# A change to a kernel

A Trainium2 kernel in Tile. Each change is traced through the code before it is run; then its result is given, and at the end why.

## The inputs

From the reference program:

~~~python
D_MODEL = 1024
BATCH = 1
SEQ = 1024
DEPTH = 2
GRID_W = 64
CTX_LEN = 256
N_MIXERS = 2
HEAD_DIM = 64
NORM_EPS = 1e-6
ATTN_SCALE = HEAD_DIM ** -0.5
A_HEADS = 16
A_KV_HEADS = 4
A_GROUP = A_HEADS // A_KV_HEADS
A_WIDTH = A_HEADS * HEAD_DIM
A_KV_WIDTH = A_KV_HEADS * HEAD_DIM
A_IN = 2 * A_WIDTH + 2 * A_KV_WIDTH
ROPE_THETA = 10000.0
ROPE_AXIS_DIM = HEAD_DIM // 2
ROPE_HALF = ROPE_AXIS_DIM // 2
Q_BLOCK = 128
B_HEADS = 16
B_WIDTH = B_HEADS * HEAD_DIM
B_IN = 4 * B_WIDTH
WIN_R = 8
WIN_C = 16
N_A_LAYERS = (DEPTH + N_MIXERS - 1) // N_MIXERS
N_B_LAYERS = DEPTH // N_MIXERS
kernel_name = "hybrid_gqa_natten_prefix_dit"
_drawn_inputs = setup_inputs
def setup_inputs(seed: int = 0) -> dict:
    key = jax.random.key(seed)
    ks = jax.random.split(key, 20)
    f32 = jnp.float32
    d = D_MODEL
    nrm = lambda k, shp, s: (jax.random.normal(k, shp, f32) * s)
    return {
        "x": nrm(ks[0], (BATCH, SEQ, d), 1.0),
        "c": nrm(ks[1], (BATCH, d), 1.0),
        "ctx": nrm(ks[2], (BATCH, CTX_LEN, d), 1.0),
        "c_ctx": nrm(ks[3], (d,), 1.0),
        "norm_g": 1.0 + nrm(ks[4], (DEPTH, d), 0.02),
        "w_mod": nrm(ks[5], (DEPTH, d, 3 * d), 0.5 * d ** -0.5),
        "b_mod": nrm(ks[6], (DEPTH, 3 * d), 0.01),
        "a_w_in": nrm(ks[7], (N_A_LAYERS, d, A_IN), d ** -0.5),
        "a_q_norm_g": 1.0 + nrm(ks[8], (N_A_LAYERS, HEAD_DIM), 0.02),
        "a_k_norm_g": 1.0 + nrm(ks[9], (N_A_LAYERS, HEAD_DIM), 0.02),
        "a_w_out": nrm(ks[10], (N_A_LAYERS, A_WIDTH, d), A_WIDTH ** -0.5),
        "b_w_in": nrm(ks[11], (N_B_LAYERS, d, B_IN), d ** -0.5),
        "b_rpb": nrm(ks[12], (N_B_LAYERS, B_HEADS, 2 * WIN_R - 1, 2 * WIN_C - 1), 0.02),
        "b_w_out": nrm(ks[13], (N_B_LAYERS, B_WIDTH, d), B_WIDTH ** -0.5),
        "final_norm_g": 1.0 + nrm(ks[14], (d,), 0.02),
    }
def setup_inputs(seed=0):
    import zlib
    import numpy as np
    out = dict(_drawn_inputs(seed))
    spreads = {}
    factors = {'ctx': 3.171,
     'norm_g': 8.0,
     'b_mod': 8.0,
     'a_q_norm_g': 8.0,
     'a_k_norm_g': 8.0,
     'b_rpb': 59.029,
     'final_norm_g': 8.337}
    for name, (base, spread) in spreads.items():
        noise = np.random.default_rng([zlib.crc32(name.encode()), seed]).standard_normal(out[name].shape)
        drawn = base * np.exp(spread * noise) if base else spread * noise
        out[name] = __import__('jax').numpy.asarray(drawn.astype(out[name].dtype))
    for name, factor in factors.items():
        out[name] = (out[name] * factor).astype(out[name].dtype)
    return out
~~~

## The kernel

This version passes the check below. Parts that the changes do not touch are left out, as marked.

~~~python
from contextlib import ExitStack
import numpy as np
import concourse.bass as bass
import concourse.tile as tile
from concourse import mybir
from concourse.masks import make_identity
from concourse._compat import with_exitstack
F32 = mybir.dt.float32
F16 = mybir.dt.float16
BF16 = mybir.dt.bfloat16
AF = mybir.ActivationFunctionType
ALU = mybir.AluOpType
AX = mybir.AxisListType
PSUM = bass.MemoryType.PSUM
DRAM = bass.MemoryType.DRAM
P = 128
D = 1024
KT = D // P
NX = 8
NC = 2
NT = NX + NC
TOK = NT * P
HD = 64
NH = 16
NKV = 4
EPS = 1e-6
WS = 32.0
# ... lines 28 to 33 stand in the diff
        it = min(live, key=lambda e: e[1] + e[2] * e[3])
        try:
            c = next(it[0])
            it[3] += c
            yield c
        except StopIteration:
            live.remove(it)
def once(f):
    f()
    yield 1.0
def run_all(g):
    for _ in g:
# ... lines 46 to 52 stand in the diff
    com = ctx.enter_context(tc.tile_pool(name="com", bufs=2))
    dram = ctx.enter_context(tc.tile_pool(name="dram", bufs=1, space=DRAM))
    psum = ctx.enter_context(tc.tile_pool(name="psum", bufs=2, space=PSUM))
    def ps_pj(name, dt=F32, shape=(P, 512)):
        return psum.tile(list(shape), dt, name=name, tag="pj", bufs=2)
    def ps_mx(name, dt=F32, shape=(P, 512)):
        return psum.tile(list(shape), dt, name=name, tag="mx", bufs=2)
    def ps_st(name):
        return psum.tile([P, 512], F32, name=name, tag="st", bufs=2)
    def ps_pv(name):
        return psum.tile([P, 4, 65], F32, name=name, tag="pv", bufs=2)
    start_order = ExitStack()
    start_order.enter_context(tc.manual_schedule(engines={mybir.EngineType.SP}))
    idf = main.tile([P, P], F32, name="idf")
    make_identity(nc, idf)
    id16 = main.tile([P, P], F16, name="id16")
# ... lines 69 to 72 left out
    S.dma_start(cct, cc)
    cth = main.tile([P, 2 * KT], F32, name="cth")
    S.activation(cth, cct, AF.Tanh, scale=0.5)
    s2 = main.tile([P, KT, 32], F32, name="s2")
    G.memset(s2, 0.0)
    V.scalar_tensor_tensor(s2[:, :, 0:2], cth.rearrange("p (a b) -> p a b", b=2), 1.0,
                           cct.rearrange("p (a b) -> p a b", b=2), op0=ALU.add, op1=ALU.mult)
    sel = main.tile([P, 2], F32, name="sel")
    S.dma_start(sel, sel_c)
    ng = main.tile([P, 2, KT], F32, name="ng")
    S.dma_start(ng, norm_g)
    bsc = main.tile([P, 2, 2, KT], F32, name="bsc")
    S.dma_start(bsc, b_cols)
    gb = main.tile([P, 2, KT], F32, name="gb")
    V.scalar_tensor_tensor(gb.rearrange("p a b -> p (a b)"), bsc[:, 1].rearrange("p a b -> p (a b)"), 1.0,
                           ng.rearrange("p a b -> p (a b)"), op0=ALU.add, op1=ALU.mult)
# ... lines 89 to 92 left out
    gate_d = dram.tile([2, 2, D], F32, name="gate_d")
    def mod_cols(l, kt, pool=None):
        if pool is not None:
# ... lines 96 to 102 left out
        else:
            tiles = []
            for j in range(KT // 2):
                st = com.tile([P, 2, 2, P], F32, name=f"wm{l}{kt}{j}", tag="stage", bufs=4)
# ... lines 107 to 110 left out
        ps = (ps_mx if l == 0 else ps_pj)(f"pm{l}{kt}", shape=(P, 2, P))
# ... lines 112 to 121 left out
    def mod_gates(l):
        ps = ps_pj(f"pmg{l}")
        for step in range(KT // 2):
            for j in range(4):
                kt, n = 2 * step + j // 2, j % 2
                st = com.tile([P, 512], F32, name=f"wg{l}{step}{j}", tag="stage", bufs=4)
# ... lines 128 to 139 left out
    def rstd_from(pool, ss, n, mul, add, tag):
        ms = pool.tile([P, 8], F32, name="ms_" + tag, tag="ms" + tag, bufs=2)
        V.tensor_scalar(ms[:, 0:n], ss, mul, add, op0=ALU.mult, op1=ALU.add)
        rs = pool.tile([P, 8], F32, name="rs_" + tag, tag="rs" + tag, bufs=2)
        G.tensor_tensor(rs[:, 0:n], ms[:, 0:n], mhalf[:, 0:n], op=ALU.pow)
        return rs
    def ln_tile(pool, xt, l, s, hi, lo, c0, nm):
        jk = pool.tile([P, D], BF16, name="xj" + nm, tag="xj", bufs=1)
        ss = pool.tile([P, 1], F32, name="lss" + nm, tag="lss", bufs=2)
        S.activation(jk, xt, AF.Square, accum_out=ss)
        rs = rstd_from(pool, ss, 1, 1.0 / D, EPS, "ln")
        V.tensor_scalar_mul(xt, xt, rs[:, 0:1])
        for hf in range(2):
# ... lines 153 to 166 left out
        st = com.tile([P, 512], F32, name="ws" + nm, tag="stage", bufs=4)
# ... lines 168 to 170 left out
        S.activation(h, st, AF.Copy, scale=WS)
        V.scalar_tensor_tensor(o, st, WS, h, op0=ALU.mult, op1=ALU.subtract)
# ... lines 173 to 175 left out
        for kt in range(KT):
# ... lines 177 to 193 left out
    k1 = ap.tile([P, NKV, TOK], F16, name="k1")
    k2 = ap.tile([P, NKV, TOK], F16, name="k2")
    v1 = ap.tile([P, NT, NKV, 129], F16, name="v1")
# ... lines 197 to 211 left out
        G.tensor_tensor(sq, qn, qn, op=ALU.mult)
        ss = pool.tile([P, 4], F32, name="qss" + nm, tag="qss", bufs=2)
        V.tensor_reduce(ss, sq, axis=AX.X, op=ALU.add)
        rs = rstd_from(pool, ss, n, 1.0 / HD, EPS * WS * WS, "q")
# ... lines 216 to 239 left out
    lp = lpool.enter_context(tc.tile_pool(name="lpool", bufs=1))
# ... lines 241 to 269 left out
        xt = xstage[t // 4][:, t % 4] if t < NX else lp.tile([P, D], F32, name=f"xt{t}", tag="xt", bufs=2)
        DM.dma_start(xt, x[t * P:(t + 1) * P, :] if t < NX else cx[(t - NX) * P:(t - NX + 1) * P, :])
        jk = lp.tile([P, D], BF16, name=f"xj{t}", tag="xj", bufs=1)
        ss = lp.tile([P, 1], F32, name=f"xss{t}", tag="lss", bufs=2)
        S.activation(jk, xt, AF.Square, accum_out=ss)
        rs = rstd_from(lp, ss, 1, 1.0 / D, EPS, "ln")
# ... lines 276 to 279 left out
        ps = ps_pj(f"pl{t0}{kt}", shape=(P, n, P))
# ... lines 281 to 292 left out
        vv = ps[:, 256:512].rearrange("p (h d) -> p h d", d=HD)
# ... lines 294 to 306 left out
        return psum.tile([P, 512], F32, name=f"pkv{t}", tag=tag, bufs=2)
# ... lines 308 to 311 left out
    for kt in range(KT):
# ... lines 313 to 330 left out
    for kt in range(KT):
# ... lines 332 to 335 left out
    hold = {}
# ... lines 337 to 346 left out
        for kt in range(KT):
# ... lines 348 to 356 left out
    aq = apool2.enter_context(tc.tile_pool(name="aq", bufs=2))
    NPAIR = NH // 2
# ... lines 359 to 362 left out
    def a_proj(u, at):
        q16s = {}
        def mm(b):
# ... lines 366 to 370 left out
                    aq.tile([P, n, 2, P], F16, name=f"{w}{u}{pt_}", tag=f"{w}{pt_}", bufs=2) for w in ("q1", "q2")
# ... lines 372 to 374 left out
            ps = ps_pj(f"pa{u}{b}", shape=(P, 2, 2, P))
# ... lines 376 to 392 left out
        def post(b):
            q1, q2 = pairs[(u, b // 2)][0:2]
# ... lines 395 to 399 left out
        def mgen(b):
            q1, _, _, mxs = pairs[(u, b // 2)]
            g = u // 2
            for i in range(2):
                if b < NX // 2:
                    for t in (2 * (b % 2), 2 * (b % 2) + 1):
                        for ch in range(2):
                            pm = ps_mx(f"pm{u}{b}{i}{t}{ch}")
# ... lines 408 to 411 left out
                pm = ps_mx(f"pmc{u}{b}{i}", shape=(P, 2, 256))
                t0 = 2 * (b % 2)
# ... lines 414 to 418 left out
        def rows(pt_):
            q2, mxs = pairs[(u, pt_)][1], pairs[(u, pt_)][3]
            n = PTN[pt_]
            for i in range(2):
                if pt_ < 2:
                    mx = aq.tile([P, 4], F32, name=f"mx{u}{pt_}{i}", tag="mxa", bufs=2)
                    V.tensor_reduce(mx, mxs[i], axis=AX.X, op=ALU.max)
                else:
                    mx = mxs[i][:, :, 2]
                nm16 = aq.tile([P, 4], F16, name=f"nm{u}{pt_}{i}", tag="nm", bufs=2)
                V.tensor_scalar(nm16[:, 0:n], mx[:, 0:n], -1.0, CSH, op0=ALU.mult, op1=ALU.add)
                put_rows(nm16, [q2[64:65, :, i, :]], n, f"{u}{pt_}{i}")
                yield 200
        items = []
        for b in range(NT // 2):
# ... lines 434 to 439 left out
            items.append((mm(b), v, v + w, 5120))
            items.append((post(b), vp, vp + 0.01, 220))
            items.append((mgen(b), vm, vm + mw, m))
            if b in (1, 3, 4):
                items.append((rows(b // 2), vm + mw + 0.01, vm + mw + 0.02, 400))
        return items
    def put_rows(nm16, dst, ntile, nm):
        for k, d in enumerate(dst):
            n = min(4, ntile - 4 * k)
            pr = ps_mx(f"pr{nm}{k}")
            for j in range(n):
                T.matmul(pr[64:65, j * P:(j + 1) * P], nm16[:, 4 * k + j:4 * k + j + 1], id16, start=True, stop=True)
            S.copy(d, pr[64:65, 0:n * P].rearrange("p (t q) -> p t q", q=P))
    def o_evict(pool, pv, og, n, sz, t0, i, nm):
        rs = pool.tile([P, 4], F32, name="ors" + nm, tag="ors", bufs=2)
        V.reciprocal(rs[:, 0:n], pv[:, 0:n, 64])
        for t in range(n):
            V.scalar_tensor_tensor(og[:, t, i * HD:(i + 1) * HD], pv[:, t, 0:HD], rs[:, t:t + 1],
                                   sz[:, t0 + t, i * HD:(i + 1) * HD], op0=ALU.mult, op1=ALU.mult)
    nsplit = [0]
    def p_split(hi, lo, p32, every=7):
        nsplit[0] += 1
        eng = V if nsplit[0] % every == 0 else G
        eng.tensor_tensor(lo, p32, hi, op=ALU.subtract)
    def pv_mm(pv, hi, lo, v, n, first, last):
        for t in range(n):
            c = slice(t * P, (t + 1) * P)
            T.matmul(pv[:, t, :], hi[:, c], v[:, 0:65], start=first and t == 0, stop=False)
            T.matmul(pv[:, t, 0:HD], hi[:, c], v[:, 65:129], start=False, stop=False)
            T.matmul(pv[:, t, :], lo[:, c], v[:, 0:65], start=False, stop=last and t == n - 1)
# ... lines 470 to 478 stand in the diff
                                       src[:, 0:n].rearrange("p t f -> p (t f)"))
            return
        po = psum.tile([P, 4, P], F32, name="po" + nm, tag="pv", bufs=2)
        for t in range(n):
            T.transpose(po[:, t, :], og[:, t, :], idf)
        pf = po[:, 0:n].rearrange("p t q -> p (t q)")
        S.copy(hi[:, u, c], pf)
        V.tensor_tensor(lo[:, u, c], pf, hi[:, u, c], op=ALU.subtract)
    og_t = {}
    def a_att(u, pt_):
        q1, q2, sz, _ = pairs[(u, pt_)]
        g = u // 2
        n = PTN[pt_]
        pend = []
        def flush(lag):
            while len(pend) > lag:
                pend.pop(0)()
        def p_tiles(st, nm):
            ph = aq.tile([P, 512], F16, name="ph" + nm, tag="ph", bufs=5)
            S.activation(ph, st, AF.Exp)
            p32 = aq.tile([P, 512], F32, name="pf" + nm, tag="pf", bufs=3)
            S.activation(p32, st, AF.Exp)
            pl = aq.tile([P, 512], F16, name="pl" + nm, tag="pl", bufs=5)
            p_split(ph, pl, p32, 6)
            return ph, pl
        og = aq.tile([P, 4, P], F32, name=f"og{u}{pt_}", tag="og", bufs=2)
        for i in range(2):
            pvs = ps_pv(f"pv{u}{i}{pt_}")
            if pt_ < 2:
                for kt in range(NT):
                    st = ps_st(f"st{u}{i}{pt_}{kt}")
                    kc = slice(kt * P, (kt + 1) * P)
                    so = st.rearrange("p (t q) -> p t q", q=P)
                    T.matmul(so, k1[:, g, kc], q1[:, :, i, :], start=True, stop=False)
                    T.matmul(so, k2[0:65, g, kc], q2[0:65, :, i, :], start=False, stop=True)
                    ph, pl = p_tiles(st, f"{u}{i}{pt_}{kt}")
                    pend.append(lambda pvs=pvs, ph=ph, pl=pl, kt=kt: pv_mm(
                        pvs, ph, pl, v1[:, kt, g, :], 4, kt == 0, kt == NT - 1))
                    flush(3)
                    yield 800
            else:
                st = ps_st(f"stc{u}{i}")
                for j in range(2):
                    kc = slice((NX + j) * P, (NX + j + 1) * P)
                    o = st[:, j * 256:(j + 1) * 256].rearrange("p (t q) -> p t q", q=P)
                    T.matmul(o, k1[:, g, kc], q1[:, :, i, :], start=True, stop=False)
                    T.matmul(o, k2[0:65, g, kc], q2[0:65, :, i, :], start=False, stop=True)
                ph, pl = p_tiles(st, f"c{u}{i}")
# ... lines 527 to 532 left out
            def fin(pvs=pvs, i=i):
                o_evict(aq, pvs, og, n, sz, 0, i, f"{u}{i}{pt_}")
                if i == 1:
                    if pt_ < 2:
                        o_out(aq, og, 4, o_hi, o_lo, u, pt_ * 512, f"{u}{pt_}")
                    else:
                        o_out(aq, og, 2, oc_hi, oc_lo, u, 0, f"{u}c")
# ... lines 540 to 546 left out
        for hf in range(2):
# ... lines 548 to 556 left out
    items = a_proj(0, -first)
# ... lines 558 to 567 left out
    for kt in range(KT):
        v = 2.1 + 0.5 * kt + (0.0 if kt % 2 == 0 else -0.1)
        items.append((once(lambda kt=kt: mod_cols(1, kt)), v, v + 0.01, 1))
# ... lines 571 to 578 left out
    def a_out(t, halves=(0, 1), tag="st"):
        op = ops["op"]
        s = 0 if t < NX else 1
        if gts.get("s") != s:
            gts["s"], gts["t"] = s, op.tile([P, D], F32, name=f"gt{t}", tag="gt", bufs=1)
            DM.dma_start(gts["t"], gate_d[0, s:s + 1, :].broadcast_to([P, D]))
        if t not in x1s:
            x1s[t] = op.tile([P, D], F32, name=f"x1{t}", tag="x1", bufs=4)
            DM.dma_start(x1s[t], x[t * P:(t + 1) * P, :] if t < NX else cx[(t - NX) * P:(t - NX + 1) * P, :])
        x1 = x1s[t]
        oh, ol = (o_hi, o_lo) if t < NX else (oc_hi, oc_lo)
        c = slice(t * P, (t + 1) * P) if t < NX else slice((t - NX) * P, (t - NX + 1) * P)
        for hf in halves:
            ps = psum.tile([P, 512], F32, name=f"poa{t}{hf}", tag=tag, bufs=2)
            hc = slice(hf * 512, (hf + 1) * 512)
            w = wout["a"][hf]
            n = 0
            for kt in range(KT):
                for a, b in ((0, 0), (0, 1), (1, 0)):
                    T.matmul(ps, (oh, ol)[a][:, kt, c], w[b][:, kt, :], start=n == 0, stop=n == 3 * KT - 1)
                    n += 1
                yield 640
            tm = op.tile([P, 512], F32, name=f"tm{t}{hf}", tag="tm", bufs=2)
            V.tensor_tensor(tm, ps, gts["t"][:, hc], op=ALU.mult)
            G.tensor_tensor(x1[:, hc], x1[:, hc], tm, op=ALU.add)
        if t < NX and halves[-1] == 1:
            DM.dma_start(x1_d[t * P:(t + 1) * P, :], x1)
    items.append((load_wout(a_w_out, "a"), 7.3, 7.47, 1600))
    items.append((once(open_out), 7.36, 7.37, 1))
    OV, OW = 7.4, 0.12
    for hf in range(2):
        for t in range(4):
            v = OV + OW * (4 * hf + t)
            items.append((a_out(t, (hf,), tag="pj"), v, v + OW, 5120))
    run_all(timeline(items))
    apool2.close()
    apool.close()
    bpool = ctx.enter_context(tc.tile_pool(name="bpool", bufs=1))
    hb_hi = bpool.tile([P, KT, TOK], F16, name="hb_hi")
    hb_lo = bpool.tile([P, KT, TOK], F16, name="hb_lo")
    tc.swap_default_side()
    lnpool = ExitStack()
    lnp = lnpool.enter_context(tc.tile_pool(name="lnpool", bufs=1))
    tc.swap_default_side()
    def b_ln(t):
        yield from ln_tile(lnp, x1s[t], 1, 0 if t < NX else 1, hb_hi, hb_lo, t * P, f"b{t}")
# ... lines 625 to 652 stand in the diff
        for kt in range(KT):
            def src(st, kt=kt):
                a = b_w_in[kt * P:(kt + 1) * P, u * P:u * P + 1]
                DM.dma_start(st.rearrange("p (r c) -> p r c", c=P),
                             bass.AP(a.tensor, a.offset, [[4 * D, P], [D, 4], [1, P]]))
            load_w(wb[u], src, kt, 1, 512, f"b{u}{kt}")
            yield 1.0
# ... lines 660 to 673 stand in the diff
            for kt in range(KT):
                for a, b in ((0, 0), (0, 1), (1, 0)):
                    T.matmul(ps[:, 0:n], wt[a][:, kt, which * P:(which + 1) * P], hb[b][:, kt, c0:c0 + n],
                             start=m == 0, stop=m == 3 * KT - 1)
                    m += 1
# ... lines 679 to 700 stand in the diff
                t = 2 * b + j
                m = 0
                for kt in range(KT):
                    for a, w in ((0, 0), (0, 1), (1, 0)):
                        if b < NX // 2:
                            T.matmul(ps[:, :, j, :], hb[a][:, kt, t * P:(t + 1) * P], wt[w][:, kt, 256:512],
                                     start=m == 0, stop=m == 3 * KT - 1)
                        else:
                            T.matmul(ps[:, 0, j, :], hb[a][:, kt, t * P:(t + 1) * P], wt[w][:, kt, 256:384],
                                     start=m == 0, stop=m == 3 * KT - 1)
                        m += 1
                        if m % 3 == 0:
                            yield 320
# ... lines 714 to 833 stand in the diff
            if step[0] == "l":
                yield from b_ln(t)
            else:
                for hf in ((0, 1) if len(step) == 2 else (int(step[2]),)):
                    run_all(a_out(t, (hf,), "pv" if (t + hf) % 2 else "st"))
                    yield 5120
    run_all(steps("l0 o8 l1 o9 l2 o4 l3 l8 o50 l9 o60 l4 o70"))
    items = [(steps("o51 o61 l5 o71 l6 l7"), 0, 0.8, 5120 * 3 + 450 * 6), (b_load(0), 0.05, 0.6, 8),
             (b_qk(0), 0.82, 1.8, 23040)]
    run_all(timeline(items))
    lnpool.close()
    opool.close()
    ypool.close()
    tc.swap_default_side()
# ... lines 848 to 875 stand in the diff
    fin_c = {}
    def b_out(t, tag):
        if not fin_c:
            fin_c["g1"] = bq.tile([P, D], F32, name="g1", tag="sz")
            DM.dma_start(fin_c["g1"], gate_d[1, 0:1, :].broadcast_to([P, D]))
            fin_c["fg"] = bq.tile([P, D], F32, name="fg", tag="q1")
# ... lines 882 to 889 stand in the diff
        for hf in range(2):
            ps = psum.tile([P, 512], F32, name=f"pob{t}{hf}", tag=tag, bufs=2)
            hc = slice(hf * 512, (hf + 1) * 512)
            n = 0
            for kt in range(KT):
                for a, b in ((0, 0), (0, 1), (1, 0)):
                    T.matmul(ps, (ob_hi, ob_lo)[a][:, kt, c], wout["b"][hf][b][:, kt, :], start=n == 0,
                             stop=n == 3 * KT - 1)
                    n += 1
# ... lines 899 to 913 stand in the diff
def _tables():
    idx = np.arange(GW * GR)
    col, row = idx // GR, idx % GR
    inv = (np.float32(10000.0) ** (-np.arange(0, 32, 2, dtype=np.float32) / np.float32(32))).astype(np.float32)
    ang = np.stack([row.astype(np.float32)[:, None] * inv, col.astype(np.float32)[:, None] * inv], 1)
    cos, sin = np.cos(ang), np.sin(ang)
    c64 = np.stack([cos, cos], 2).reshape(-1, HD)
    s64 = np.stack([sin, -sin], 2).reshape(-1, HD)
    lay = lambda a: np.ascontiguousarray(a.reshape(NX, P, HD).transpose(1, 0, 2)).astype(np.float32)
    p = np.arange(P)
    c_, r_ = p // GR, p % GR
    r0 = np.clip(r_ - 4, 0, 8)
    rowok = (r_[None, :] >= r0[:, None]) & (r_[None, :] < r0[:, None] + 8)
    lt = c_[None, :] < c_[:, None]
    q = np.zeros((P, 5, P), bool)
    q[:, 0] = rowok
    q[:, 1] = rowok & ~lt
# ... lines 931 to 952 stand in the diff
        "cx": i["ctx"][0],
        "cc": np.stack([i["c"][0], i["c_ctx"]], -1).reshape(KT, P, 2).transpose(1, 0, 2).reshape(P, 2 * KT),
        "norm_g": i["norm_g"].reshape(2, KT, P).transpose(2, 0, 1),
        "b_cols": i["b_mod"][:, 0:2 * D].reshape(2, 2, KT, P).transpose(3, 1, 0, 2),
        "sel_c": (np.arange(P)[:, None] % 32 == np.arange(2)[None, :]).astype(np.float32),
        "w_mod": i["w_mod"],
        "b_mod": i["b_mod"],
        "a_w_in": i["a_w_in"][0],
        "a_qg": i["a_q_norm_g"],
        "a_kg": i["a_k_norm_g"],
# ... lines 963 to 975 stand in the diff
    for name, a in arrs.items():
        a = np.ascontiguousarray(a)
        arrays[f"in_{name}"] = a
        args.append(nc.dram_tensor(f"in_{name}", a.shape, _mybir.dt.from_np(a.dtype), kind="ExternalInput").ap())
    args.append(nc.dram_tensor("out_0", (GR * GW, D), _mybir.dt.float32, kind="ExternalOutput").ap())
    with _tile.TileContext(nc, schedule_with_timeline_sim=True) as tc:
        trunk_kernel(tc, *args)
    r = _run(nc, [arrays], core_ids=[0])
    o = np.asarray(r.results[0]["out_0"])
    return np.ascontiguousarray(o.reshape(GW, GR, D).transpose(1, 0, 2)).reshape(1, GR * GW, D)
~~~

## The check

Each version is built for the chip and then run in the instruction-level simulator with its race detector on. The run must end, and the outputs must be finite and agree with the reference within bounds. A version can fail by a data race, a semaphore race, a deadlock, NaN or inf, wrong values, a read of memory that it has not written, or a refusal by the build. The simulator fills memory that was never written with NaN and refuses most reads of bytes that still belong to an earlier tile. Tile gives a tile its slot at its first write; tiles of one tag take their slots in the order in which the code first writes them, while other ready work may be reordered; a deadlock over slots is found when the kernel is built. The race detector takes semaphore waits and drains, with what follows from them, as order. Queue order serves between TensorE's matmuls and transposes, except in the row-tile case below; on another engine it does not order a compute instruction's write after an earlier compute instruction's read, whatever the distance. It also counts as data races, when nothing orders them, two engines on one PSUM bank and 32-partition quadrant, reads included; two matmuls from different row tiles of one tiling mode into one bank and quadrant; and two Pool instructions in which different Q7 cores both read or both write the same 16 partitions, the cores being counted from each operand's start partition. A wait on an engine's compute instruction covers its earlier compute instructions. Most reads of SBUF or PSUM bytes last written under another tensor's name are refused, padding included.

## Change 1, to the kernel above

~~~diff
--- before.py
+++ after.py
@@ -28,6 +28,8 @@
 CSH = 3.0
 NEG = -1.0e30
 GW, GR = 64, 16
+BEV, BLAG = 3, 2
+BP0, BP1 = -0.05, 0.92
 def timeline(items):
     live = [[g, float(a), (float(b) - a) / tot, 0.0] for g, a, b, tot in items]
     while live:
@@ -46,7 +48,7 @@
         pass
 @with_exitstack
 def trunk_kernel(ctx, tc, x, cx, cc, norm_g, b_cols, sel_c, w_mod, b_mod, a_w_in, a_qg, a_kg, a_w_out,
-                 b_w_in, rpb, rpbf, b_w_out, fin_g, cos_t, sin_t, mask_q, mask_k, out):
+                 b_w_in, rpb, b_w_out, fin_g, cos_t, sin_t, mask_q, out):
     nc = tc.nc
     V, S, G, T, DM = nc.vector, nc.scalar, nc.gpsimd, nc.tensor, nc.sync
     main = ctx.enter_context(tc.tile_pool(name="main", bufs=1))
@@ -470,9 +472,9 @@
     def o_out(pool, og, n, hi, lo, u, c0, nm):
         c = slice(c0, c0 + n * P)
         if u < NPAIR - 1:
-            oh = pool.tile([P, 4, P], F16, name="oh" + nm, tag="oh" if pool is aq else "ch", bufs=1 if pool is aq else 2)
+            oh = pool.tile([P, 4, P], F16, name="oh" + nm, tag="oh", bufs=1)
             S.copy(oh[:, 0:n], og[:, 0:n])
-            ol = pool.tile([P, 4, P], F16, name="ol" + nm, tag="ol" if pool is aq else "cl", bufs=1 if pool is aq else 2)
+            ol = pool.tile([P, 4, P], F16, name="ol" + nm, tag="ol", bufs=1)
             V.tensor_tensor(ol[:, 0:n], og[:, 0:n], oh[:, 0:n], op=ALU.subtract)
             for dst, src in ((hi, oh), (lo, ol)):
                 DM.dma_start_transpose(dst[:, u, c].rearrange("p (t q) -> p t q", q=P),
@@ -625,28 +627,24 @@
     bq = ctx.enter_context(tc.tile_pool(name="bq", bufs=2))
     ob_hi = main.tile([P, KT, NX * P], F16, name="ob_hi", tag="Y0")
     ob_lo = main.tile([P, KT, NX * P], F16, name="ob_lo", tag="Y1")
-    toe = []
-    for nm, src in (("q", rpb), ("k", rpbf)):
-        td = dram.tile([GR, NH, 31, GR], F32, name="toe" + nm)
-        with tc.issue_after(hold["dma"]):
-            for r in range(GR):
-                a = bass.AP(src.tensor, src.offset + 15 - r, [[31 * 31, NH], [31, 31], [1, GR]])
-                DM.dma_start(td[r], a)
-        toe.append(td)
+    toe = dram.tile([GR, NH, 31, GR], F32, name="toe")
+    with tc.issue_after(hold["dma"]):
+        for r in range(GR):
+            a = bass.AP(rpb.tensor, rpb.offset + 15 - r, [[31 * 31, NH], [31, 31], [1, GR]])
+            DM.dma_start(toe[r], a)
     bpairs = {}
     tabs = {}
     hb = (hb_hi, hb_lo)
-    def b_table(h, w):
-        td, mk_, nm = ((toe[0], mq, "q"), (toe[1], mk, "k"))[w]
-        tb = bl.tile([P, 5, P], F32, name=f"tb{nm}{h}", tag="tb" + nm, bufs=2)
-        tabs[(h, w)] = tb
+    def b_table(h):
+        tb = bl.tile([P, 5, P], F32, name=f"tb{h}", tag="tb", bufs=2)
+        tabs[h] = tb
         flat = tb[:, 1:4].rearrange("p a b -> p (a b)")
         for c in range(8):
             DM.dma_start(flat[c * GR:(c + 1) * GR, :],
-                         td[:, h].rearrange("r e k -> r (e k)")[:, (7 - c) * GR:(7 - c) * GR + 384])
-        G.tensor_tensor(tb[:, 0], tb[:, 1], mk_[:, 0], op=ALU.add)
-        G.tensor_tensor(tb[:, 4], tb[:, 3], mk_[:, 4], op=ALU.add)
-        G.tensor_tensor(tb[:, 1:4], tb[:, 1:4], mk_[:, 1:4], op=ALU.add)
+                         toe[:, h].rearrange("r e k -> r (e k)")[:, (7 - c) * GR:(7 - c) * GR + 384])
+        G.tensor_tensor(tb[:, 0], tb[:, 1], mq[:, 0], op=ALU.add)
+        G.tensor_tensor(tb[:, 4], tb[:, 3], mq[:, 4], op=ALU.add)
+        G.tensor_tensor(tb[:, 1:4], tb[:, 1:4], mq[:, 1:4], op=ALU.add)
     wb = {}
     def b_load(u):
         wb[u] = x_pair(u % 2, f"wb{u}")
@@ -660,14 +658,11 @@
     def b_qk(u):
         wt = wb[u]
         q1 = bq.tile([P, 2, NX * P], F16, name=f"bq1{u}", tag="q1")
-        q2 = bq.tile([P, 2, NX * P], F16, name=f"bq2{u}", tag="q2")
         k1_ = bq.tile([P, 2, TOK], F16, name=f"bk1{u}", tag="k1")
-        k2_ = bq.tile([P, 2, TOK], F16, name=f"bk2{u}", tag="k2")
-        v1_ = bq.tile([P, NT, 2, 129], F16, name=f"bv1{u}", tag="v1")
+        k2_ = bq.tile([P, TOK], F16, name=f"bk2{u}", tag="k2")
+        v1_ = bq.tile([P, NT, 2, P], F16, name=f"bv1{u}", tag="v1")
         sz = bq.tile([P, NX, P], F32, name=f"bsz{u}", tag="sz")
-        bpairs[u] = (q1, q2, k1_, k2_, v1_, sz)
-        G.memset(k2_[64:65], 1.0)
-        G.memset(v1_[:, :, :, 64:65], 2.0 * WS * WS)
+        bpairs[u] = (q1, k1_, k2_, v1_, sz)
         for which, c0, n in ((0, 0, 512), (1, 0, 512), (1, 1024, 256), (0, 512, 512), (1, 512, 512)):
             ps = ps_pj(f"pb{u}{which}{c0}")
             m = 0
@@ -679,22 +674,21 @@
                     if m % 3 == 0:
                         yield 640 * n / 512
             for i in range(2):
-                src = ps[i * 64:(i + 1) * 64, 0:n]
+                own, oth = slice(i * 64, i * 64 + 64), slice(64 - i * 64, 128 - i * 64)
+                src = ps[own, 0:n]
                 cs = slice(c0, c0 + n)
                 if which == 0:
                     sc = HD ** -0.5 / WS
-                    S.activation(q1[0:64, i, cs], src, AF.Copy, scale=sc)
-                    V.scalar_tensor_tensor(q1[64:128, i, cs], src, sc, q1[0:64, i, cs], op0=ALU.mult,
+                    S.activation(q1[own, i, cs], src, AF.Copy, scale=sc)
+                    V.scalar_tensor_tensor(q1[oth, i, cs], src, sc, q1[own, i, cs], op0=ALU.mult, op1=ALU.subtract)
+                else:
+                    S.activation(k1_[own, i, cs], src, AF.Copy, scale=1.0 / WS)
+                    V.scalar_tensor_tensor(k2_[own, cs], src, 1.0 / WS, k1_[own, i, cs], op0=ALU.mult,
                                            op1=ALU.subtract)
-                    V.tensor_copy(q2[0:64, i, cs], q1[0:64, i, cs])
-                else:
-                    S.activation(k1_[0:64, i, cs], src, AF.Copy, scale=1.0 / WS)
-                    V.scalar_tensor_tensor(k2_[0:64, i, cs], src, 1.0 / WS, k1_[0:64, i, cs], op0=ALU.mult,
-                                           op1=ALU.subtract)
-                    V.tensor_copy(k1_[64:128, i, cs], k1_[0:64, i, cs])
+                    V.tensor_copy(k1_[oth, i, cs], k1_[own, i, cs])
     def b_vz(u):
         wt = wb[u]
-        v1_, sz = bpairs[u][4:6]
+        v1_, sz = bpairs[u][3:5]
         for b in range(NT // 2):
             ps = ps_pj(f"pvz{u}{b}", shape=(P, 2, 2, P))
             for j in range(2):
@@ -714,120 +708,102 @@
             for j in range(2):
                 vv = ps[:, 0, j].rearrange("p (h d) -> p h d", d=HD)
                 S.copy(v1_[:, 2 * b + j, :, 0:HD], vv)
-                V.tensor_tensor(v1_[:, 2 * b + j, :, 65:129], vv, v1_[:, 2 * b + j, :, 0:HD], op=ALU.subtract)
+                V.tensor_tensor(v1_[:, 2 * b + j, :, HD:P], vv, v1_[:, 2 * b + j, :, 0:HD], op=ALU.subtract)
             if b < NX // 2:
                 th = bq.tile([P, 2 * P], F32, name=f"bth{u}{b}", tag="th", bufs=1)
                 zf = ps[:, 1].rearrange("p t f -> p (t f)")
                 S.activation(th, zf, AF.Tanh, scale=0.5 / WS)
                 V.scalar_tensor_tensor(sz[:, 2 * b:2 * b + 2].rearrange("p t f -> p (t f)"), th, 1.0, zf,
                                        op0=ALU.add, op1=ALU.mult)
-    def b_max(u, i):
-        q1, q2, k1_, k2_, v1_, sz = bpairs[u]
-        tq = tabs[(2 * u + i, 0)]
-        mn = bl.tile([P, NX], F32, name=f"bmn{u}{i}", tag="bmn", bufs=2)
-        mc = bl.tile([P, NX], F32, name=f"bmc{u}{i}", tag="bmc", bufs=2)
-        for t in range(NX):
-            lo_, hi_ = max(0, t - 1), min(NX, t + 2)
-            n = hi_ - lo_
-            pm = ps_mx(f"bpm{u}{i}{t}", shape=(P, 4, P))
-            T.matmul(pm[:, 0:n].rearrange("p a b -> p (a b)"), q1[0:64, i, t * P:(t + 1) * P],
-                     k1_[0:64, i, lo_ * P:hi_ * P], start=True, stop=True)
-            tsel = tq[:, 2:5:2] if t == 0 else (tq[:, 0:3:2] if t == NX - 1 else tq[:, 1:4])
-            jk = bl.tile([P, 3, P], BF16, name=f"jk{u}{i}{t}", tag="jk", bufs=1)
-            V.tensor_tensor_reduce(jk[:, 0:n], pm[:, 0:n], tsel, op0=ALU.add, op1=ALU.max, scale=1.0,
-                                   scalar=-3.0e38, accum_out=mn[:, t:t + 1])
-            yield 170
-            if t % 2:
-                pm = ps_mx(f"bpc{u}{i}{t}", shape=(P, 2, 256))
-                for j in range(2):
-                    T.matmul(pm[:, j, :], q1[0:64, i, (t - 1 + j) * P:(t + j) * P], k1_[0:64, i, NX * P:TOK],
-                             start=True, stop=True)
-                V.tensor_reduce(mc[:, t - 1:t + 1], pm, axis=AX.X, op=ALU.max)
-                yield 220
-        V.tensor_tensor(mn, mn, mc, op=ALU.max)
-        nm16 = bl.tile([P, NX], F16, name=f"bnm{u}{i}", tag="bnm", bufs=2)
-        V.tensor_scalar(nm16, mn, -1.0, CSH, op0=ALU.mult, op1=ALU.add)
-        put_rows(nm16, [q2[64:65, i, c * 512:(c + 1) * 512].rearrange("p (t q) -> p t q", q=P) for c in range(2)], NX,
-                 f"b{u}{i}")
-        yield 300
-    def b_att(u, i, halves=(0, 1)):
-        q1, q2, k1_, k2_, v1_, sz = bpairs[u]
-        tk = tabs[(2 * u + i, 1)]
+    def b_att(u):
+        q1, k1_, k2_, v1_, sz = bpairs[u]
         pend = []
         def flush(lag):
             while len(pend) > lag:
                 pend.pop(0)()
-        def s_block(kt, qc, n, nm):
-            st = ps_st(nm)
-            kc = slice(kt * P, (kt + 1) * P)
-            T.matmul(st[:, 0:n], k1_[:, i, kc], q1[:, i, qc], start=True, stop=False)
-            T.matmul(st[:, 0:n], k2_[0:65, i, kc], q2[0:65, i, qc], start=False, stop=True)
-            return st
-        pn = {}
-        for hf in halves:
-            pvs = ps_pv(f"bpv{u}{i}{hf}")
-            if i == 0:
-                og_t[hf] = bl.tile([P, 4, P], F32, name=f"bog{u}{hf}", tag=f"og{hf}", bufs=1)
-            og = og_t[hf]
-            for j in range(2):
-                st = s_block(NX + j, slice(hf * 512, (hf + 1) * 512), 512, f"bsc{u}{i}{hf}{j}")
-                nm = f"{u}{i}{hf}{j}"
-                ch = bl.tile([P, 512], F16, name="bch" + nm, tag="ch", bufs=2)
-                S.activation(ch, st, AF.Exp)
-                cf = bl.tile([P, 512], F32, name="bcf" + nm, tag="cf", bufs=2)
-                S.activation(cf, st, AF.Exp)
-                cl = bl.tile([P, 512], F16, name="bcl" + nm, tag="cl", bufs=2)
-                p_split(ch, cl, cf)
-                pend.append(lambda pvs=pvs, ch=ch, cl=cl, j=j: pv_mm(
-                    pvs, ch, cl, v1_[:, NX + j, i, :], 4, j == 0, False))
-                flush(2)
-                yield 850
-            if len(halves) == 2:
-                blocks = [(kt, 0, NX) for kt in (range(0, 5) if hf == 0 else range(5, 8))]
-            else:
-                blocks = [(kt, 4 * hf, 4 * hf + 4) for kt in (range(0, 5) if hf == 0 else range(3, 8))]
-            for kt, q_lo, q_hi in blocks:
-                lo_, hi_ = max(q_lo, kt - 1), min(q_hi, kt + 2)
-                m = hi_ - lo_
-                n = m * P
-                st = s_block(kt, slice(lo_ * P, hi_ * P), n, f"bsn{u}{i}{hf}{kt}")
-                nm = f"{u}{i}{hf}{kt}"
-                pb = bl.tile([P, 3, P], F32, name="bpn" + nm, tag="pn", bufs=2)
-                sv = st[:, 0:n].rearrange("p (a b) -> p a b", b=P)
-                ix = [0 if (kt, t) == (1, 0) else 4 if (kt, t) == (6, 7) else 2 + t - kt for t in range(lo_, hi_)]
-                if ix[-1] - ix[0] == m - 1:
-                    V.tensor_tensor(pb[:, 0:m], sv, tk[:, ix[0]:ix[-1] + 1], op=ALU.add)
-                else:
-                    V.tensor_tensor(pb[:, 0:3:2], sv[:, 0:3:2], tk[:, ix[0]:ix[2] + 1:ix[2] - ix[0]], op=ALU.add)
-                    V.tensor_tensor(pb[:, 1], sv[:, 1], tk[:, 2], op=ALU.add)
-                ph = bl.tile([P, 3, P], F16, name="bph" + nm, tag="pnh", bufs=5)
-                S.activation(ph[:, 0:m], pb[:, 0:m], AF.Exp)
-                S.activation(pb[:, 0:m], pb[:, 0:m], AF.Exp)
-                pl = bl.tile([P, 3, P], F16, name="bpl" + nm, tag="pnl", bufs=5)
-                p_split(ph[:, 0:m], pl[:, 0:m], pb[:, 0:m])
-                for t in range(lo_, hi_):
-                    pn[(kt, t)] = (ph[:, t - lo_], pl[:, t - lo_])
-                yield 320
-            def fin(pvs=pvs, og=og, hf=hf):
-                todo = [(kt, t) for kt in range(NX) for t in range(hf * 4, hf * 4 + 4) if abs(kt - t) <= 1]
-                for x_, (kt, t) in enumerate(todo):
-                    ph, pl = pn[(kt, t)]
-                    o, v = pvs[:, t % 4, :], v1_[:, kt, i, :]
-                    T.matmul(o, ph, v[:, 0:65], start=False, stop=False)
-                    T.matmul(o[:, 0:HD], ph, v[:, 65:129], start=False, stop=False)
-                    T.matmul(o, pl, v[:, 0:65], start=False, stop=x_ == len(todo) - 1)
-                o_evict(bl, pvs, og, 4, sz, hf * 4, i, f"b{u}{i}{hf}")
-                if i == 1:
-                    o_out(bl, og, 4, ob_hi, ob_lo, u, hf * 512, f"b{u}{hf}")
-            pend.append(fin)
+        def scores(o, i, t, kc):
+            rows = slice(i * 64, i * 64 + 64)
+            qc = slice(t * P, (t + 1) * P)
+            T.matmul(o, q1[:, i, qc], k1_[:, i, kc], start=True, stop=False)
+            T.matmul(o, q1[rows, i, qc], k2_[rows, kc], start=False, stop=True)
+        for hf in range(2):
+            og = bl.tile([P, 4, P], F32, name=f"bog{u}{hf}", tag="og", bufs=2)
+            for i in range(2):
+                tq = tabs[2 * u + i]
+                pv = psum.tile([P, 4, P], F32, name=f"bpv{u}{i}{hf}", tag="pv", bufs=2)
+                sums = bl.tile([P, 4, 2], F32, name=f"bsm{u}{i}{hf}", tag="sums", bufs=2)
+                for t0 in (hf * 4, hf * 4 + 2):
+                    nm = f"{u}{i}{t0}"
+                    near = {t: range(max(0, t - 1), min(NX, t + 2)) for t in (t0, t0 + 1)}
+                    off = {t0: 0, t0 + 1: len(near[t0]) + 2}
+                    nb = sum(len(r) for r in near.values()) + 4
+                    pf = bl.tile([P, 10, P], F32, name="bpf" + nm, tag="pf", bufs=2)
+                    mx = bl.tile([P, 2, 2], F32, name="bmx" + nm, tag="bmx", bufs=3)
+                    for t in (t0, t0 + 1):
+                        n = len(near[t])
+                        st = ps_st(f"bsn{u}{i}{t}")
+                        scores(st[:, 0:n * P], i, t, slice(near[t][0] * P, (near[t][-1] + 1) * P))
+                        tsel = tq[:, 2:5:2] if t == 0 else (tq[:, 0:3:2] if t == NX - 1 else tq[:, 1:4])
+                        V.tensor_tensor_reduce(pf[:, off[t]:off[t] + n],
+                                               st[:, 0:n * P].rearrange("p (a b) -> p a b", b=P), tsel, op0=ALU.add,
+                                               op1=ALU.max, scale=1.0, scalar=-3.0e38, accum_out=mx[:, t - t0, 0:1])
+                        yield 320
+                    sx = ps_mx(f"bsc{nm}", shape=(P, 2, 256))
+                    for j in range(2):
+                        scores(sx[:, j, :], i, t0 + j, slice(NX * P, TOK))
+                    V.tensor_reduce(mx[:, :, 1], sx, axis=AX.X, op=ALU.max)
+                    nmx = bl.tile([P, 2], F32, name="bnx" + nm, tag="bnx", bufs=3)
+                    V.tensor_reduce(nmx, mx, axis=AX.X, op=ALU.max)
+                    V.tensor_scalar(nmx, nmx, -1.0, CSH, op0=ALU.mult, op1=ALU.add)
+                    ph = bl.tile([P, 10, P], F16, name="bph" + nm, tag="ph", bufs=2)
+                    pl = bl.tile([P, 10, P], F16, name="bpl" + nm, tag="pl", bufs=2)
+                    for t in (t0, t0 + 1):
+                        a, j = off[t], t - t0
+                        b_ = a + len(near[t])
+                        m = nmx[:, j:j + 1]
+                        cx_ = sx[:, j, :].rearrange("p (a b) -> p a b", b=P)
+                        S.activation(ph[:, a:b_], pf[:, a:b_], AF.Exp, bias=m)
+                        S.activation(ph[:, b_:b_ + 2], cx_, AF.Exp, bias=m)
+                        S.activation(pf[:, a:b_], pf[:, a:b_], AF.Exp, bias=m, accum_out=sums[:, t % 4, 0:1])
+                        S.activation(pf[:, b_:b_ + 2], cx_, AF.Exp, bias=m, accum_out=sums[:, t % 4, 1:2])
+                        p_split(ph[:, a:b_ + 2], pl[:, a:b_ + 2], pf[:, a:b_ + 2], BEV)
+                    pht = bl.tile([P, 10, P], F16, name="bpht" + nm, tag="pht", bufs=3)
+                    plt = bl.tile([P, 10, P], F16, name="bplt" + nm, tag="plt", bufs=3)
+                    for dst, src in ((pht, ph), (plt, pl)):
+                        DM.dma_start_transpose(dst[:, 0:nb], src[:, 0:nb].rearrange("p a b -> p (a b)"))
+                    def pvs(pv=pv, pht=pht, plt=plt, i=i, t0=t0, near=near, off=off):
+                        for t in (t0, t0 + 1):
+                            keys = list(near[t]) + [NX, NX + 1]
+                            for x_, kt in enumerate(keys):
+                                T.matmul(pv[:, t % 4, :], pht[:, off[t] + x_], v1_[:, kt, i, :],
+                                         start=t % 4 == 0 and x_ == 0, stop=False)
+                                T.matmul(pv[:, t % 4, 0:HD], plt[:, off[t] + x_], v1_[:, kt, i, 0:HD], start=False,
+                                         stop=t % 4 == 3 and x_ == len(keys) - 1)
+                    pend.append(pvs)
+                    flush(BLAG)
+                    yield 1250
+                def fin(pv=pv, sums=sums, og=og, i=i, hf=hf):
+                    nm = f"{u}{i}{hf}"
+                    sm = bl.tile([P, 4], F32, name="bse" + nm, tag="bse", bufs=2)
+                    V.tensor_reduce(sm, sums, axis=AX.X, op=ALU.add)
+                    V.tensor_scalar_mul(sm, sm, 2.0 * WS * WS)
+                    V.reciprocal(sm, sm)
+                    oc = bl.tile([P, 4, HD], F32, name="boc" + nm, tag="boc", bufs=2)
+                    S.copy(oc, pv[:, :, HD:P])
+                    V.tensor_tensor(oc, pv[:, :, 0:HD], oc, op=ALU.add)
+                    for t in range(4):
+                        V.scalar_tensor_tensor(og[:, t, i * HD:(i + 1) * HD], oc[:, t], sm[:, t:t + 1],
+                                               sz[:, hf * 4 + t, i * HD:(i + 1) * HD], op0=ALU.mult, op1=ALU.mult)
+                    if i == 1:
+                        o_out(bl, og, 4, ob_hi, ob_lo, u, hf * 512, f"b{u}{hf}")
+                pend.append(fin)
+                if u == NPAIR - 1 and i == 1:
+                    flush(0)
         flush(0)
-        yield 2000
-    C_QK, C_VZ, C_BM = 40 * 640 - 8 * 320, 8 * 10 * 320 * 3 // 3, 8 * 170 + 4 * 220 + 300
+        yield 500
+    C_BP, C_BA = 23040 + 25600, 8 * 1890 + 500
     def b_proj(u):
-        return timeline([(b_qk(u), 0, 0.47, 23040), (b_vz(u), 0.47, 1, 25600),
-                         (b_max(u, 0), 0.53, 0.76, C_BM), (b_max(u, 1), 0.76, 0.99, C_BM)])
-    C_BP = 23040 + 25600 + 2 * C_BM
-    C_BA = 4 * 850 + 8 * 320 + 2000
+        return timeline([(b_qk(u), 0, 0.47, 23040), (b_vz(u), 0.47, 1, 25600)])
     def steps(txt):
         for step in txt.split():
             t = int(step[1])
@@ -848,28 +824,17 @@
     bl = ctx.enter_context(tc.tile_pool(name="bl", bufs=1))
     tc.swap_default_side()
     mq = bl.tile([P, 5, P], BF16, name="mq")
-    mk = bl.tile([P, 5, P], BF16, name="mk")
     DM.dma_start(mq, mask_q)
-    DM.dma_start(mk, mask_k)
     for h in range(2):
-        b_table(h, 0)
-    run_all(timeline([(b_vz(0), 0, 1, 25600), (b_load(1), 0, 0.5, 8), (b_max(0, 0), 0.1, 0.55, C_BM),
-                      (b_max(0, 1), 0.55, 1, C_BM),
-                      (once(lambda: b_table(0, 1)), 0.8, 0.9, 1), (once(lambda: b_table(1, 1)), 0.85, 0.9, 1)]))
+        b_table(h)
+    run_all(timeline([(b_vz(0), 0, 1, 25600), (b_load(1), 0, 0.5, 8)]))
     items = []
     for u in range(NPAIR):
-        if u < NPAIR - 1:
-            items.append((b_att(u, 0), u, u + 0.5, C_BA))
-            items.append((b_att(u, 1), u + 0.5, u + 1, C_BA))
-        else:
-            for x_, (hf, i) in enumerate(((0, 0), (0, 1), (1, 0), (1, 1))):
-                items.append((b_att(u, i, (hf,)), u + 0.25 * x_, u + 0.25 * x_ + 0.25, C_BA / 2))
+        items.append((b_att(u), u, u + 1, C_BA))
         if u + 1 < NPAIR:
-            items.append((b_proj(u + 1), u - (0.08 if u else 0), u + 0.92, C_BP))
+            items.append((b_proj(u + 1), u + BP0, u + BP1, C_BP))
             for i in range(2):
-                h = 2 * (u + 1) + i
-                items.append((once(lambda h=h: b_table(h, 0)), u + 0.05 + 0.03 * i, u + 1, 1))
-                items.append((once(lambda h=h: b_table(h, 1)), u + (0.55, 1.01)[i], u + 2, 1))
+                items.append((once(lambda h=2 * (u + 1) + i: b_table(h)), u + (0.76, 1.01)[i], u + 2, 1))
         if u + 2 < NPAIR:
             items.append((b_load(u + 2), u + 0.02, u + 0.45, 8))
     items.append((load_wout(b_w_out, "b"), 6.9, 7.2, 1600))
@@ -882,8 +847,8 @@
             DM.dma_start(fin_c["fg"], fin_g.broadcast_to([P, D]))
         g1, fg = fin_c["g1"], fin_c["fg"]
         if t == 0 or t > 3:
-            fin_c["t"] = [bq.tile([P, D], F32, name=f"{w}{t}", tag=w) for w in ("k1", "k2", "v1")]
-        xt, x2, ot = fin_c["t"]
+            fin_c["t"] = [bq.tile([P, D], F32, name=f"{w}{t}", tag=w) for w in ("k1", "v1")]
+        xt, x2 = fin_c["t"]
         DM.dma_start(xt, x1_d[t * P:(t + 1) * P, :])
         sss = [bl.tile([P, 1], F32, name=f"fss{t}{hf}", tag=f"fss{hf}", bufs=2) for hf in range(2)]
         c = slice(t * P, (t + 1) * P)
@@ -899,15 +864,15 @@
                 yield 640
             V.tensor_tensor(x2[:, hc], ps, g1[:, hc], op=ALU.mult)
             (V if t == NX - 1 else G).tensor_tensor(x2[:, hc], x2[:, hc], xt[:, hc], op=ALU.add)
-            S.activation(ot[:, hc], x2[:, hc], AF.Square, accum_out=sss[hf])
+            S.activation(xt[:, hc], x2[:, hc], AF.Square, accum_out=sss[hf])
         V.tensor_tensor(sss[0], sss[0], sss[1], op=ALU.add)
         rs = rstd_from(bl, sss[0], 1, 1.0 / D, EPS, "fin")
         for hf in range(2):
             hc = slice(hf * 512, (hf + 1) * 512)
-            V.scalar_tensor_tensor(ot[:, hc], x2[:, hc], rs[:, 0:1], fg[:, hc], op0=ALU.mult, op1=ALU.mult)
-            DM.dma_start(out[t * P:(t + 1) * P, hc], ot[:, hc])
+            V.scalar_tensor_tensor(x2[:, hc], x2[:, hc], rs[:, 0:1], fg[:, hc], op0=ALU.mult, op1=ALU.mult)
+            DM.dma_start(out[t * P:(t + 1) * P, hc], x2[:, hc])
     for t in range(4):
-        items.append((b_out(t, "pj"), 7.35 + 0.25 * t, 7.6 + 0.25 * t, 10240))
+        items.append((b_out(t, "pj"), 7.52 + 0.2 * t, 7.72 + 0.2 * t, 10240))
     for t in range(4, NX):
         items.append((b_out(t, "st"), 7.35 + 0.25 * t, 7.6 + 0.25 * t, 10240))
     run_all(timeline(items))
@@ -931,22 +896,16 @@
     q[:, 2] = rowok
     q[:, 3] = rowok & lt
     q[:, 4] = rowok
-    k = np.zeros((P, 5, P), bool)
-    k[:, 0] = rowok.T
-    k[:, 1] = (rowok & lt).T
-    k[:, 2] = rowok.T
-    k[:, 3] = (rowok & ~lt).T
-    k[:, 4] = rowok.T
     import ml_dtypes
     m = lambda b: np.where(b, 0.0, NEG).astype(ml_dtypes.bfloat16)
-    return lay(c64), lay(s64), m(q), m(k)
+    return lay(c64), lay(s64), m(q)
 def kernel(**inputs):
     import concourse.bacc as _bacc
     import concourse.tile as _tile
     from concourse import mybir as _mybir
     from concourse.bass_utils import run_bass_kernel_spmd as _run
     i = {k: np.asarray(v) for k, v in inputs.items()}
-    cos_t, sin_t, mask_q, mask_k = _tables()
+    cos_t, sin_t, mask_q = _tables()
     rp = np.pad(i["b_rpb"][0].transpose(0, 2, 1), ((0, 0), (0, 0), (8, 8)))
     arrs = {
         "x": i["x"][0].reshape(GR, GW, D).transpose(1, 0, 2).reshape(GR * GW, D),
@@ -963,13 +922,11 @@
         "a_w_out": i["a_w_out"][0],
         "b_w_in": i["b_w_in"][0],
         "rpb": rp,
-        "rpbf": rp[:, ::-1, ::-1],
         "b_w_out": i["b_w_out"][0],
         "fin_g": i["final_norm_g"][None, :],
         "cos_t": cos_t,
         "sin_t": sin_t,
         "mask_q": mask_q,
-        "mask_k": mask_k,
     }
     nc = _bacc.Bacc("TRN2", target_bir_lowering=False, num_devices=1)
     arrays, args = {}, []
~~~

### Trace

1. The hunks, in order.
- Constants `BEV, BLAG, BP0, BP1` are added. The arguments `rpbf` and `mask_k` go.
- `o_out` uses tags `oh`/`ol`, bufs=1, in either pool.
- One DRAM `toe` replaces two. `b_table(h)` has one tag `tb`, bufs=2.
- `b_qk` drops `q2` and the ones row of `k2_`. `k2_` becomes [P,1280] and `v1_` [P,10,2,128]. Hi and lo halves now sit at `own`/`oth`.
- `b_vz` writes residuals at `HD:P`.
- `b_max` and the old `b_att` go. The new `b_att` has queries on partitions, PSUM tags `st`, `mx`, `pv`, and two transposing DMAs per pair of query tiles.
- Item times change. `b_out` loses one tile and works in place. The host tables shrink.

2. Projection operands. For i=1, `own` is 64:128 and `oth` 0:64. ACT writes q hi at `q1[own]`. VectorE writes `src*sc - q1[own]` at `q1[oth]`. `k1_` gets hi in both halves, and `k2_[own, cs]` gets the residual; i=0 and i=1 use different rows. The column blocks are 0..512, 1024..1280 and 512..1024 for k, and 0..512 and 512..1024 for q, so every byte read is written. VectorE reads one PSUM and one SBUF input, so there are neither two PSUM inputs nor two SBUF quadrants.

3. Scores. `T.matmul(o, q1[:, i, qc], k1_[:, i, kc], start=True...)` contracts 128 rows, giving (qhi+qlo)·khi. The second takes 64 `rows`, giving qhi·klo: the same three terms as before. Could row tiles collide? The pair is a full-height matmul then a 64-row one, which are different tiling modes. Within one `st` or `sx` tile all 64-row matmuls have the same i, hence one row tile. A slot passes from i=0 to i=1 only after VectorE or ACT has read it, a wait that covers the PE's earlier matmuls. No two row tiles of one mode meet unordered.

4. PSUM bits. `sx` is [P,2,256] fp32, one bank. The `start=True` of j=1 clears the bits for j=0, but j=0's two matmuls are complete and only bits are cleared, as the Trainium skill's PSUM page states. `pv` is 4*128*4=2048 bytes. Its only `start` is at t%4==0, x_==0. For t%4=1 the first `pht` matmul covers all 128 columns with clear bits and overwrites; `plt` then adds to 0:64. The second pair enters the same bank later. This holds.

5. Bank sharing by readers. `sx` is read by VectorE's maximum, then by ACT, which needs `nmx` made from that maximum. `pv` is read by `S.copy(oc, ...)`, then by VectorE, which needs `oc`. Data order separates each pair.

6. Is the bias table exact in query layout? It served only a maximum before. Partition c*16+r, flat column kc*16+k, reads `toe` at e=7-c+kc and row index 15-r+k. With column difference dc=kc-8-c, e=dc+15; the row index is dr+7 plus the pad of 8. Old `rpbf` with key and query exchanged gives the same entry. The largest flat read is 112+384=496=31*16. t=0 selects entries 2,4 for tiles 0,1; t=7 selects 0,2 for tiles 6,7; t=3 selects 1..3. This matches the window of 16 columns, clipped at the edges.

7. Softmax. `pf` holds score plus bias; `mx` column 0 is its maximum and column 1 the context's. The bias is -max+3, so exp is at most about 20, which fits fp16. The printed lines use `tensor_tensor_reduce`'s main output as elementwise sums; the earlier version discarded that output, and the Trainium skill does not say what it holds. Its call gives op0 for the pairwise add and op1 for the accumulator, which fits that use.

8. Block indices. For t0=0: near sizes 2 and 3, offsets 0 and 4, nb=9. For t0=2: 3 and 3, offsets 0 and 5, nb=10. For t0=6: 3 and 2, nb=9. ACT fills a..b_ and b_..b_+2, and `p_split` fills `pl` over the same, so the transposes read nothing unwritten. Each transposed block is [key, query], the stationary form needed with `v1_[:, kt, i, :]`. Dtype is fp16, 128 partitions, SBUF destination, issued from SP like the other printed transposes, so there is one transposing stream.

9. Normalisation. `v1_` carries WS, `sz` carries 2*WS, and `sm` is multiplied by 2*WS*WS. `oc` sums columns 0:64 and 64:128. Every `sums[:, t%4, 0/1]` is written by its pair. The result agrees with the former ones column of 2*WS*WS.

10. Slots of `pht` (bufs=3), `sums` (2), `pv` (2), with lag 2. Pair 0: one pending. Pair 1: two, then fin0. Pair 2 writes slot 2, is appended, and the flush emits pvs0 and pvs1. Pair 3 reuses slot 0 after its readers; the flush emits fin0. Pair 4 writes `sums` of group 2 in group 0's slot, after fin0. The pattern repeats, and `flush(0)` ends each u. For u=7 the `po` tile also takes a `pv` slot, but inside `fin`, after that group's pv reads. No cycle.

11. Table slots. `tabs[2u]` is last read in hf=1, i=0, which ends by 12*... corrected: six pairs of 1890 = 11340 of 15620, or u+0.726. Its successor is emitted at u+0.76. `tabs[2u+1]` is replaced at u+1.01, after `b_att(u)` ends, and first read by i=1 near u+1.24. Both orders are safe.

12. Projection slots. `b_proj(u+1)` starts at u-0.05 while `b_att(u-1)` still reads the same `bq` slots. Does it write too early? The first eight yields are 5120 of 48640 over 0.97, or 0.102, so the first `q1` write is emitted at u+0.052. All reads of u-1 are emitted by u. No slot deadlock.

13. Tail. `b_att(7)` finishes hf=0 at 7560/15620, or 7.484, and its `flush(0)` is emitted before the `b_out` at 7.52 reads those columns. Tiles t≥4 begin at 8.35, after 8.0. `xt` is overwritten by Square after GpSimd has added it, and `x2` is scaled in place over an identical range. Tags `k1`, `v1` have room: 5120 against 4096 bytes.

14. Space. `bl`, without the small tiles of `b_out`: before 36608 large plus 256 small; after 50432 plus 320; +13888. `bq`, without `th`: 2*27712 before, 2*20992 after; -13440. Net +448 bytes per partition. The total cannot be formed with lines left out; the growth is small.

15. Weighing. No fault was followed to a failure. The riskiest access is the early `b_proj` write into slots still read by `b_att(u-1)`, closed by the eight yields before the first `S.activation(q1[own, i, cs], ...)`. What remains is the 448 bytes, and a transpose wider than any printed before. The forecast is a pass.

Verdict before the run: it passes the check (chance of passing: 80 in 100).

### Result

The version passed the check.

## Why change 1 passed

A near version read memory that it had not written, or went out of bounds:

~~~text
RuntimeError: Attempt to read data for sbuf tensor ob_hi_14117 (id: 2055) accessed memory that's potentially conflicting with
  - oa_hi_1207 (line 356, id: 226)
~~~

From that version to this one:

~~~diff
--- before.py
+++ after.py
@@ -873,5 +873,5 @@
             DM.dma_start(out[t * P:(t + 1) * P, hc], x2[:, hc])
     for t in range(4):
-        items.append((b_out(t, "pj"), 7.35 + 0.25 * t, 7.6 + 0.25 * t, 10240))
+        items.append((b_out(t, "pj"), 7.52 + 0.2 * t, 7.72 + 0.2 * t, 10240))
     for t in range(4, NX):
         items.append((b_out(t, "st"), 7.35 + 0.25 * t, 7.6 + 0.25 * t, 10240))
~~~

It holds because `b_att(7)` writes its first 512 `ob_hi` columns before `b_out(0)` reads them in emitted order. Each pair of query tiles yields 320+320+1250 = 1890. Four pairs make 7560 of `C_BA` = 15620, so `timeline` resumes `b_att(7)` at 7 + 7560/15620 = 7.484. There `if u == NPAIR - 1 and i == 1: flush(0)` runs `fin`, and `o_out` writes kt=7 with `S.copy(hi[:, u, c], pf)`. `b_out(0)` now starts at 7.52.

The near version started it at 7.35. Its kt=7 matmuls came after seven yields of 640, at 7.35 + 0.25·4480/10240 = 7.459, ahead of 7.484. Tile orders accesses by the order in which the code writes them, so nothing made that read wait. `ob_hi` kt=7 was unwritten, and the bytes still belonged to `oa_hi`, as the message says. `ob_hi` has tag `Y0`; that `oa_hi` held the same slot is likely, its allocation being left out. The message names no matmul; kt=7 of t=0 is the likely one.

The earlier kernel also used 7.35, but there the quarter item (0, 1) flushed at about 7.25 + 0.25·3300/3980 = 7.457, just before 7.459. The rule, that most reads of bytes last written under another name are refused, is the check's.

On a chip. No chip run of this version is shown, and a pass in the simulator leaves that open.

The trace in hindsight. The forecast was right. Step 13 decided it: 7560/15620 gives 7.484, before 7.52, and tiles from 4 on start at 8.35, after the second half's flush near 7.968. Step 13 has one false phrase: "after GpSimd has added it"; for t=7, `(V if t == NX - 1 else G)` gives the add to VectorE, and the data order is the same. Step 15 calls the early `b_proj` write the riskiest access, while the near version broke at the `b_out` start.

Step 7 rested on a guess about the main output of `tensor_tensor_reduce`, and step 14 on a space total with parts left out. The pass settles both for build and simulator.

To carry over. When items in a timed emission list are merged or re-costed, recompute when the last producing block is emitted and compare it with the consumer's first read of that block, since Tile follows the emitted order.
